# A change to a kernel

A Trainium2 kernel in raw Bass. Each change is traced through the code before it is run; then its result is given, and at the end why.

## The inputs

From the reference program:

~~~python
D_MODEL = 1024
BATCH = 1
SEQ = 256
DEPTH = 2
GRID_W = 64
CTX_LEN = 256
EPS = 1e-6
N_HEADS = 8
HEAD_DIM = 64
V_DIM = 2 * HEAD_DIM
QK_W = N_HEADS * 2 * HEAD_DIM
ATTN_W = N_HEADS * V_DIM
ROPE_HALF = HEAD_DIM // 2
ROPE_BASE = 10000.0
Q_BLOCK = 128
POOL_SIZES = (2, 4, 8, 16)
N_POOL_GROUPS = 4
POOL_W = D_MODEL
POOL_G = POOL_W // N_POOL_GROUPS
CONV_W = D_MODEL
CONV_K = 3
N_BRANCH = 3
N_MOD = 6
N_KEYS = 128
N_EXPERTS = N_KEYS * N_KEYS
PEER_HEADS = 8
PEER_TOPK = 16
PEER_QDIM = 256
PEER_HALF = PEER_QDIM // 2
PEER_CHUNK = 128
Q_OFF = 0
K_OFF = Q_OFF + QK_W
V_OFF = K_OFF + QK_W
POOL_OFF = V_OFF + ATTN_W
CIN_OFF = POOL_OFF + POOL_W
CB_OFF = CIN_OFF + CONV_W
CC_OFF = CB_OFF + CONV_W
GATE_OFF = CC_OFF + CONV_W
IN_W = GATE_OFF + N_BRANCH * D_MODEL
RET_HEADS = (3 * D_MODEL // 8) // HEAD_DIM
MOBA_HEADS = (3 * D_MODEL // 8) // HEAD_DIM
CONV_GROUPS = (D_MODEL // 4) // HEAD_DIM
RET_WIDTH = RET_HEADS * HEAD_DIM
MOBA_WIDTH = MOBA_HEADS * HEAD_DIM
def setup_inputs(seed=0):
    out = dict(first_inputs(seed))
    for name, value in second_inputs(seed + 1).items():
        if name != "x":
            out[name + "_2"] = value
    return out
def setup_inputs(seed=0):
    import zlib
    import numpy as np
    out = dict(_drawn_inputs(seed))
    spreads = {}
    factors = {'q_norm_g': 4.801,
     'k_norm_g': 4.751,
     'attn_norm_g': 3.327,
     'pool_scale': 2.853,
     'ffn1_norm_2': 4.408,
     'mix_norm_2': 2.769,
     'conv_b_2': 3.161,
     'conv_ln_g_2': 34.615,
     'conv_ln_b_2': 31.696,
     'ffn2_norm_2': 5.445,
     'final_norm_2': 7.434}
    for name, (base, spread) in spreads.items():
        noise = np.random.default_rng([zlib.crc32(name.encode()), seed]).standard_normal(out[name].shape)
        drawn = base * np.exp(spread * noise) if base else spread * noise
        out[name] = __import__('jax').numpy.asarray(drawn.astype(out[name].dtype))
    for name, factor in factors.items():
        out[name] = (out[name] * factor).astype(out[name].dtype)
    return out
~~~

## The kernel

This version passes the check below. Parts that the changes do not touch are left out, as marked.

~~~python
import math
from contextlib import ExitStack
import numpy as np
# ... lines 4 to 9 stand in the diff
ACT = mybir.ActivationFunctionType
X = mybir.AxisListType.X
D = 1024
TX = 256
KD = 8
NH = 8
EPS = 1e-6
POOL_OFF = 3072
CIN_OFF = 4096
CB_OFF = 5120
CC_OFF = 6144
GATE_OFF = 7168
DFF = 2816
FB = DFF // 128
# ... lines 24 to 30 left out
class Tok:
    def __init__(self, sem, need=False, count=0):
        self.sem, self.need, self.count = sem, need, count
class Engine:
    def __init__(self, sem):
        self.sem, self.ops, self.last = sem, [], None
# ... lines 37 to 39 left out
        self.last = tok
# ... lines 41 to 50 left out
        for _, _, _, _, tok, inc in self.ops:
# ... lines 52 to 56 left out
        for after, fn, args, kw, tok, inc in self.ops:
# ... lines 58 to 75 left out
class Slot:
    def __init__(self, ap, sem=None):
        self.ap, self.sem, self.count, self.free, self.held = ap, sem, 0, [], False
class Ring:
    def __init__(self, slots):
        self.slots, self.n = slots, 0
    def take(self):
        s = self.slots[self.n % len(self.slots)]
        self.n += 1
        return self.take() if s.held else s
def constants():
    t = np.arange(TX)
    ident = np.eye(128, dtype=np.float32)
    inv = (10000.0 ** (-np.arange(16, dtype=np.float64) / 16)).astype(np.float32)
    rows, cols = (t // 64).astype(np.float32), (t % 64).astype(np.float32)
    ang = np.concatenate([rows[:, None] * inv, cols[:, None] * inv], -1).astype(np.float64)
    rope = np.stack([np.cos(ang), np.sin(ang)], 1).astype(np.float32)
    pool = np.zeros((4, TX, TX), np.float32)
    for g, w in enumerate((2, 4, 8, 16)):
        lo, hi = w // 2, w - 1 - w // 2
# ... lines 96 to 102 left out
    mask = np.zeros((128, 256), np.float32)
# ... lines 104 to 106 left out
    misc = np.concatenate([ret, moba, np.arange(16)]).astype(np.float32)[None, :]
    return {
        "k_ident": ident,
        "k_rope": rope.reshape(TX, 64),
        "k_pool": pool.reshape(4 * TX, TX),
        "k_decay": decay.astype(np.float32).reshape(6 * TX, TX),
        "k_mask": mask,
        "k_misc": misc,
    }
def build(nc, I, out, taps=None):
    ctx = ExitStack()
    with ctx:
        def sb(name, shape, dt=F32):
            return ctx.enter_context(nc.sbuf_tensor(name, shape, dt))
        def sem(name):
            return ctx.enter_context(nc.semaphore(name))
        PE, AC, DV, SP, PO = (Engine(sem(f"s_{n}")) for n in ("pe", "act", "dve", "sp", "pool"))
        mm, tr = nc.tensor.matmul, nc.tensor.transpose
        act, copy = nc.scalar.activation, nc.scalar.copy
# ... lines 126 to 132 stand in the diff
            return BIG[:, at:at + b * D].rearrange("p (b n) -> p b n", b=b)
        class Place:
            pass
        first = Place()
        first.XT, first.QT, first.KT = by_col(0, 512), by_col(4096, 512), by_col(8192, 512)
        first.VV, first.MM, first.UU = by_tok(12288, 4), by_tok(16384, 4), by_tok(4096, 4)
        first.PL, first.CV, first.XC = first.KT, first.QT, first.XT
        second = Place()
        second.XT, second.QT, second.KT = by_col(0, 256), by_col(2048, 256), by_col(4096, 512)
        second.VV, second.MM, second.UU = by_tok(16384, 4), by_tok(12288, 2), by_tok(8192, 2)
        second.PL, second.CV, second.XC = by_col(10240, 256), by_col(8192, 256), by_col(10240, 256)
        second.AT, second.G0 = by_tok(8192, 2), by_tok(24576, 2)
# ... lines 145 to 167 stand in the diff
        gat = Ring([Slot(gbuf[:, i * 1024:(i + 1) * 1024], sem(f"s_g{i}")) for i in range(NG)])
        big = Ring([Slot(gbuf[:, i * 1024:(i + 1) * 1024]) for i in range(3)])
        tmp = Ring([Slot(gbuf[:, i * 512:(i + 1) * 512]) for i in range(6, 2 * NG)])
        wide = Ring([Slot(gbuf[:, i * 512:(i + 1) * 512]) for i in range(2 * NG)])
        side = Ring([Slot(sc[:, i * 512:(i + 1) * 512]) for i in range(4)] +
                    [Slot(BIG[:, 10240 + i * 512:10240 + (i + 1) * 512]) for i in range(4)])
        side4 = Ring(side.slots[0:4])
        sideb = Ring([Slot(BIG[:, 24576 + i * 1024:24576 + (i + 1) * 1024]) for i in range(2)])
        sts = Ring([Slot(st[:, i * 16:(i + 1) * 16]) for i in range(8)])
        small = [Slot(None, sem("s_small0"))]
        def new_small():
            small.append(Slot(None, sem(f"s_small{len(small)}")))
        def tap(name, ap, after):
            if taps is not None:
                s = Slot(None, sem("tap_" + name))
                d = nc.dram_tensor("tap_" + name, list(ap.shape), ap.dtype, kind="ExternalOutput").ap()
                taps.append(("tap_" + name, SP.dma(nc.sync.dma_start, s, d, ap, after=after)))
# ... lines 185 to 188 left out
        def fence():
            at = edge()
            for e in (PE, AC, DV):
                e.wait(at)
            return at
# ... lines 194 to 198 left out
        def load_small(dst, src, after=()):
            return SP.dma(nc.sync.dma_start, small[-1], dst, src, after=after)
        def load_w(src, rows, n):
            s = ring.take()
            dst = s.ap[:, 0:rows * n].rearrange("p (k n) -> p k n", k=rows)
            tok = SP.dma(nc.sync.dma_start, s, dst, src.rearrange("(k p) n -> p k n", p=128), after=s.free)
            return s, dst, tok
        def bc(ap, shape):
            return ap.to_broadcast(shape)
        t_id = load_small(ident[:, :], I["k_ident"])
        load_small(rope[:, :, :, :].rearrange("p b c f -> p b (c f)"),
                   I["k_rope"].rearrange("(b p) c -> p b c", p=128))
        load_small(mask[:, :], I["k_mask"])
        load_small(misc[:, :], I["k_misc"].to_broadcast([128, 56]))
        xr = I["x"].rearrange("a (b p) n -> p (a b) n", p=128)
        cr = I["ctx"].rearrange("a (b p) n -> p (a b) n", p=128)
        load_small(H[:, 0:2, :], xr)
        load_small(H[:, 2:4, :], cr)
        rows = sc[:, 0:1024]
        t_x = None
        for r0, n, src in ((0, 2, I["norm1_g"]), (2, 2, I["norm2_g"]), (4, 2, I["ffn1_norm_2"]), (6, 2, I["mix_norm_2"]),
                           (8, 2, I["ffn2_norm_2"]), (10, 1, I["c"]), (11, 1, I["c_ctx"].rearrange("(a n) -> a n", a=1)),
                           (12, 3, I["conv_w"][0]), (15, 3, I["conv_w"][1])):
            t_x = load_small(rows[r0:r0 + n, :], src)
# ... lines 223 to 229 stand in the diff
            t = PE(tr, b.ap[:, k * 18:(k + 1) * 18], rows[0:18, k * 128:(k + 1) * 128], ident[0:18, 0:18],
                   after=t_x)
        t_cols = AC(copy, cols[:, :, :], b.ap[:, 0:144].rearrange("p (k r) -> p k r", k=8), after=t)
        t1 = AC(act, cs[:, :, :], cols[:, :, CC:CC + 2], ACT.Sigmoid, after=t_cols)
        b.free = [t_cols]
        t_cs = DV(tt, cs[:, :, :], cs[:, :, :], cols[:, :, CC:CC + 2], ALU.mult, after=t1)
        t = DV(vcopy, posr, pos, after=t_x)
        b = ps.take()
        t = PE(tr, b.ap[:, 0:2], posr, ident[0:2, 0:2], after=t)
        t = DV(vcopy, posf[:, :], b.ap[:, 0:2], after=t)
        b.free = [t]
        for b2 in range(2):
            a0, a1 = ang[:, b2, 0, :], ang[:, b2, 1, :]
            t = DV(ts, a0, misc[:, 0:40], posf[:, b2:b2 + 1], None, ALU.mult, after=t)
            t = DV(ts, a1, a0, 1.0 / (2 * math.pi), MAGIC, ALU.mult, ALU.add, after=t)
            t = DV(ts, a1, a1, -MAGIC, None, ALU.add, after=t)
            for c in (TWO_PI_A, TWO_PI_B, TWO_PI_C):
                t = DV(stt, a0, a1, -c, a0, ALU.mult, ALU.add, after=t)
# ... lines 248 to 250 left out
            t = DV(ts, a1, a1, -1.0, HALF_PI, ALU.mult, ALU.add, after=t)
            t = AC(act, a0, a0, ACT.Sin, after=t)
            t = AC(act, a1, a1, ACT.Sin, after=t)
        t_ang = t
        def rstd(dst, ss, n, after):
            t = DV(ts, dst, ss, 1.0 / n, EPS, ALU.mult, ALU.add, after=after)
            t = AC(act, dst, dst, ACT.Sqrt, after=t)
            return DV(recip, dst, dst, after=t)
        def square_sum(tb, n, after):
            b = ps.take()
            t = AC(act, b.ap, H[:, tb, n * 512:(n + 1) * 512], ACT.Square, accum_out=ssq[:, tb, n:n + 1],
# ... lines 262 to 268 stand in the diff
            r = v.ap[:, 0:hi - lo]
            t = DV(tt, r, ssq[:, lo:hi, 0], ssq[:, lo:hi, 1], ALU.add, after=[sums, v.free, h_ready])
            for tb in tbs:
                t_ss[tb], t_rs[tb] = [], t
            t_r = rstd(r, r, D, t)
            for tb in tbs:
                s = (bufs or big).take()
                dg = s.ap[:, 0:128]
                t = DV(ts, dg, ident[:, :], v.ap[:, tb - lo:tb - lo + 1], None, ALU.mult, after=[t_r, s.free])
                v.free = [t]
                yield
                for half in range(2):
                    b = ps.take()
                    for j in range(4):
                        k = half * 4 + j
                        t2 = PE(mm, b.ap[:, j * 128:(j + 1) * 128], H[:, tb, k * 128:(k + 1) * 128], dg,
                                start=True, stop=True, after=[t, b.free, h_ready])
                    ev = []
                    yield
                    for j in range(4):
                        k = half * 4 + j
                        o, i = XT[:, k, (tb - t0) * 128:(tb - t0 + 1) * 128], b.ap[:, j * 128:(j + 1) * 128]
                        if half:
                            if shift is None:
                                ev.append(DV(ts, o, i, scale(k, tb), None, ALU.mult, after=t2))
                            else:
                                ev.append(DV(ts, o, i, scale(k, tb), shift(k, tb), ALU.mult, ALU.add, after=t2))
                        elif shift is None:
# ... lines 297 to 302 stand in the diff
        def gemm(bank, parts, after):
            n = len(parts)
            for i, (l, r) in enumerate(parts):
                t = PE(mm, bank, l, r, start=(i == 0), stop=(i == n - 1), after=after if i == 0 else ())
            return t
        def evac_copy(i, dst, src, after):
            if i % 2:
                return DV(vcopy, dst, src, after=after)
            return AC(copy, dst, src, after=after)
        def modulation(l, at, out):
            mrow = BIG[0:2, 4096:4096 + 6144]
            new_small()
            t_b = load_small(mrow, I["b_mod"][l:l + 1, :].to_broadcast([2, 6144]), after=at)
            for n in range(12):
                s, w, tw = load_w(I["w_mod"][l][:, n * 512:(n + 1) * 512], 8, 512)
                b = ps.take()
                t = gemm(b.ap[0:2, :], [(cs[:, k, :], w[:, k, :]) for k in range(8)], [tw, t_cs, b.free])
# ... lines 320 to 344 left out
        def head_norm(b, t_b, nh, w, gain, dst, after=(), bufs=None):
# ... lines 346 to 375 left out
        def qkv(l, L, XT, ns, tbs, t_xt, toks, bufs, t0=0):
            wl = I["w_in"][l]
# ... lines 378 to 388 left out
            for n in ns:
                s, w, tw = load_w(wl[:, n * 512:(n + 1) * 512], 8, 512)
                for tb in tbs:
# ... lines 392 to 408 left out
                    src = s1
                    yield
                    if tb < 2:
# ... lines 412 to 416 left out
                        src = s2
# ... lines 418 to 421 left out
        def attention(l, L, t_in):
            QT, KT, VV, MM = L.QT, L.KT, L.VV, L.AT
            hand_over(wide)
            def scores(u):
                u.v = sts.take()
                u.e, ts_ = [], []
                bs = []
# ... lines 429 to 441 left out
            def combine(u):
                v, (e0, e1), nk = u.v, u.e, u.nk
                t = DV(recip, v.ap[:, 2:4], v.ap[:, 2:4], after=u.t)
                t0 = DV(tt, v.ap[:, 3:4], v.ap[:, 3:4], lam[:, l:l + 1], ALU.mult, after=[t, t_lam])
# ... lines 446 to 469 left out
            def norm(qb, t):
# ... lines 471 to 479 left out
                t = DV(tt, m3, m3, bc(arow[:, :].unsqueeze(1), [128, 8, 128]), ALU.mult, after=[t, t_qkg])
            units = []
            for qb in (range(4) if l == 0 else range(2)):
                for h in range(NH):
                    u = Place()
                    u.qb, u.h, u.k0 = qb, h, 0 if qb < 2 else 256
                    u.nk = 512 - u.k0
                    units.append(u)
            arow8 = Slot(sc[:, 0:1024])
            arow8.free = edge()
            n = len(units)
            for i in range(n + 3):
                for lag, stage in ((0, scores), (2, turn), (3, values), (1, combine)):
# ... lines 493 to 499 stand in the diff
            NT = ntb * 128
            ns = ntb // 2
            wl = I["w_in"][l]
            ups = []
            for n in range(2):
                s, w, tw = load_w(wl[:, POOL_OFF + n * 512:POOL_OFF + (n + 1) * 512], 8, 512)
                for tb in range(ntb):
                    b = ps.take()
                    t = gemm(b.ap, [(XT[:, k, tb * 128:(tb + 1) * 128], w[:, k, :]) for k in range(8)],
                             [tw, t_xt, b.free])
                    yield
                    t2 = evac_copy(0, UU[:, tb, n * 512:(n + 1) * 512], b.ap, [t, at])
                    b.free = [t2]
                    ups.append(t2)
                s.free = [t]
            s, w, tw = load_w(I["k_pool"], 8, 256)
# ... lines 516 to 531 left out
            for hh in range(2):
# ... lines 533 to 535 left out
                for j in range(4):
                    cb = hh * 4 + j
                    bs = []
# ... lines 539 to 566 left out
            for n in range(2):
                nn = slice(n * 512, (n + 1) * 512)
                for br in range(3):
                    s, w, tw = load_w(wl[:, GATE_OFF + br * 1024 + n * 512:GATE_OFF + br * 1024 + (n + 1) * 512], 8, 512)
                    if br == 1:
                        s2, w2, _ = load_w(I["pool_w"][l].rearrange("g c d -> (g c) d"), 8, 256)
                        scale = s2.ap[:, 2048:3072]
# ... lines 574 to 577 left out
                    for tb in range(ntb):
                        tk = slice(tb * 128, (tb + 1) * 128)
# ... lines 580 to 618 left out
        def mixer_end(l, L, t_gate):
            XT, MM = L.XT, L.MM
# ... lines 621 to 623 left out
            xts = []
# ... lines 625 to 643 left out
        def project(wt, XT, tbs, xts, l, t_gate):
            hts = []
            for n in range(2):
                nn = slice(n * 512, (n + 1) * 512)
                s, w, tw = load_w(wt[:, nn], 8, 512)
                g, tg = None, None
                for tb in tbs:
                    if tb % 2 == 0 and t_gate is not None:
                        g, tg = gate_to_sb(l, 2, n, tb // 2, t_gate)
                    b = ps.take()
                    t = gemm(b.ap, [(XT[:, k, tb * 128:(tb + 1) * 128], w[:, k, :]) for k in range(8)],
                             [tw, xts, b.free])
                    s.free = [t]
                    if t_gate is None:
                        t = DV(tt, H[:, tb, nn], b.ap, H[:, tb, nn], ALU.add, after=t)
                        b.free = [t]
                    else:
                        m = tmp.take()
                        t = DV(tt, m.ap, b.ap, g.ap, ALU.mult, after=[t, tg, m.free])
                        b.free = [t]
                        g.free = [t]
                        t = DV(tt, H[:, tb, nn], H[:, tb, nn], m.ap, ALU.add, after=t)
                        m.free = [t]
                    hts.append(t)
                    square_sum(tb, n, t)
            return hts
        XN = by_tok(12288, 4)
        KY = BIG[:, 16384:18432].rearrange("p (c k) -> p c k", c=16)
        SS = BIG[:, 18432:20480].rearrange("p (c k) -> p c k", c=16)
        ACCB = BIG[:, 20480:21504]
        o = [21504]
        def small_f(n, dt=F32):
            a = BIG[:, o[0]:o[0] + n]
            o[0] += n
            assert o[0] <= 24576
            return a.bitcast(dt) if dt != F32 else a
        v16, i16, i16f = small_f(256), small_f(256, U32), small_f(256)
        tsc, posu, au, bu = small_f(128), small_f(128, U32), small_f(128, U32), small_f(128, U32)
# ... lines 682 to 688 stand in the diff
            fence()
            ntb = 4 if l == 0 else 2
            NT = ntb * 128
            PQ = BIG[:, 4096:4096 + 16 * NT].rearrange("p (c t) -> p c t", c=16)
            for tb in range(ntb):
                for half in range(2):
                    b = ps.take()
                    for j in range(4):
                        k = half * 4 + j
                        t = PE(tr, b.ap[:, j * 128:(j + 1) * 128], XT[:, k, tb * 128:(tb + 1) * 128], ident[:, :],
                               after=[b.free, t_xt])
                    t = evac_copy(half, XN[:, tb, half * 512:(half + 1) * 512], b.ap, t)
                    b.free = [t]
            s, w, tw = load_w(I["peer_keys"][l].rearrange("h i k d -> (h i k) d"), 16, 128)
            for c4 in range(4):
                b = ps.take()
# ... lines 705 to 709 left out
            for n in range(4):
                s, w, tw = load_w(I["peer_wq"][l][:, n * 512:(n + 1) * 512], 8, 512)
# ... lines 712 to 722 left out
        def route(l, PQ, tb):
# ... lines 724 to 781 left out
            g3 = gw.rearrange("p (h k) -> p h k", h=8)
# ... lines 783 to 792 left out
        def experts(l, tb, t_gate, out):
# ... lines 794 to 821 left out
            for n in range(2):
                nn = slice(n * 512, (n + 1) * 512)
                b, tg = gate_rows(l, 5, n, tb // 2, t_gate)
                t2 = DV(tt, ACCB[:, nn], ACCB[:, nn], b.ap, ALU.mult, after=[t, tg])
                b.free = [t2]
                t = DV(tt, H[:, tb, nn], H[:, tb, nn], ACCB[:, nn], ALU.add, after=t2)
                square_sum(tb, n, t)
            out.append(t)
        def run(gen):
            for _ in gen:
                pass
        def weave(main, other, every):
            n = 0.0
            for _ in main:
                n += 1
                while n >= every:
                    n -= every
                    next(other, None)
            run(other)
# ... lines 841 to 897 stand in the diff
            t_c = load_small(sc[0:31, 0:256], I["conv_w_2"][l], after=at)
            t_c = load_small(sc[31:32, 0:256], I["conv_b_2"][l:l + 1, :], after=at)
            load_small(sc[:, 256:512], I["conv_ln_g_2"][l:l + 1, :].to_broadcast([128, 256]), after=at)
            t_ln = load_small(sc[:, 512:768], I["conv_ln_b_2"][l:l + 1, :].to_broadcast([128, 256]), after=at)
            b = ps.take()
            for cb in range(2):
                t = PE(tr, b.ap[:, cb * 32:(cb + 1) * 32], sc[0:32, cb * 128:(cb + 1) * 128], ident[0:32, 0:32],
                       after=[b.free, t_ln])
# ... lines 906 to 914 stand in the diff
                    for j in range(3):
                        t = PE(tr, b.ap[:, j * 128:(j + 1) * 128], Z[:, tb, z0 + j * 128:z0 + (j + 1) * 128],
                               ident[:, :], after=[b.free, t4])
                    t = evac_copy(0, RT[:, q, :, tb * 128:(tb + 1) * 128],
                                  b.ap[:, 0:384].rearrange("p (j t) -> p j t", j=3), [t, at])
                    b.free = [t]
                    t_rt.append(t)
            def rotated(tb):
                cosr, sinr = ang[:, tb, 1, 0:32], ang[:, tb, 0, 0:32]
                cosm, sinm = ang[:, tb, 1, 32:40], ang[:, tb, 0, 32:40]
                out = []
                for (z0, w, cosx, sinx) in ((0, 32, cosr, sinr), (1536, 8, cosm, sinm)):
                    a, c = big.take(), big.take()
                    zz = Z[:, tb, z0:z0 + 768].rearrange("p (h w) -> p h w", h=12)[:, :, 0:2 * w]
# ... lines 929 to 933 left out
                    cb_ = bc(cosx.unsqueeze(1).unsqueeze(1), sh)
                    sb_ = bc(sinx.unsqueeze(1).unsqueeze(1), sh)
                    t1 = DV(tt, m1, z4, cb_, ALU.mult, after=[tz_[tb], a.free, t_ang])
                    t2 = DV(tt, m2, z4, sb_, ALU.mult, after=[c.free])
                    t3 = DV(tt, z4[:, :, 0, :], m1[:, :, 0, :], m2[:, :, 1, :], ALU.subtract, after=[t1, t2])
                    t4 = DV(tt, z4[:, :, 1, :], m1[:, :, 1, :], m2[:, :, 0, :], ALU.add, after=[t1, t2])
                    a.free = c.free = [t3, t4]
                    out += [t3, t4]
# ... lines 942 to 971 stand in the diff
            pad = pd.ap[:, 0:572].rearrange("p (c t) -> p c t", c=2)
            tz = DV(nc.vector.memset, pd.ap[:, 0:572], 0.0, after=pd.free)
            t = DV(tt, pad[:, :, 30:286], bs[0][0].ap.rearrange("p (c t) -> p c t", c=2),
                   sg.ap[:, 0:512].rearrange("p (c t) -> p c t", c=2), ALU.mult, after=[t, tz, bs[0][1]])
            bs[0][0].free = [t]
            tcv = []
            def taps31(t):
                for k in range(31):
                    for cb in range(2):
                        y = cv.ap[:, cb * 256:(cb + 1) * 256]
                        src = pad[:, cb, k:k + 256]
                        if k == 0:
                            tcv.append(DV(ts, y, src, CB31[:, cb, 0:1], CB31[:, cb, 31:32], ALU.mult, ALU.add,
                                          after=[t, cv.free, t_cw]))
                        else:
                            tcv[cb] = DV(stt, y, src, CB31[:, cb, k:k + 1], y, ALU.mult, ALU.add, after=tcv[cb])
# ... lines 988 to 1100 left out
            t = DV(tt, y2, y2, bc(sc[:, 256:512].unsqueeze(1), [128, 2, 256]), ALU.mult, after=[t, t_ln])
            t = DV(tt, y2, y2, bc(sc[:, 512:768].unsqueeze(1), [128, 2, 256]), ALU.add, after=t)
            s2.free = [t]
            t = AC(act, YM[:, 0:2, 768:1024], y2, ACT.Silu, after=[t, at])
            s1.free = [t]
            at = fence()
            if l == 0:
                tap("ym", YM[:, 0:2, :], edge())
            xts = []
            for tb in range(2):
                for half in range(2):
                    b = ps.take()
                    for j in range(4):
# ... lines 1114 to 1124 stand in the diff
            lam_init = 0.8 - 0.6 * math.exp(-0.3 * l)
            new_small()
            load_small(lv, I["lam_vecs"][l:l + 1].rearrange("a b c -> a (b c)").to_broadcast([128, 256]), after=at)
            load_small(qkg[:, 0, :], I["q_norm_g"][l:l + 1, :].to_broadcast([128, 64]), after=at)
            load_small(qkg[:, 1, :], I["k_norm_g"][l:l + 1, :].to_broadcast([128, 64]), after=at)
            t = load_small(arow[:, :], I["attn_norm_g"][l:l + 1, :].to_broadcast([128, 128]), after=at)
            t_g = DV(ts, arow[:, :], arow[:, :], 1.0 - lam_init, None, ALU.mult, after=t)
            l3 = lv.rearrange("p (a b c) -> p a b c", a=2, b=2)
            t = DV(tt, l3[:, :, 0, :], l3[:, :, 0, :], l3[:, :, 1, :], ALU.mult, after=t)
            t = DV(red, lam[:, 2:4], l3[:, :, 0, :], X, ALU.add, after=t)
            t = AC(act, lam[:, 2:4], lam[:, 2:4], ACT.Exp, after=t)
            t = DV(tt, lam[:, 3:4], lam[:, 3:4], lam[:, 2:3], ALU.subtract, after=t)
            return t_g, DV(ts, lam[:, l:l + 1], lam[:, 3:4], -lam_init, None, ALU.add, after=t)
        def colA(l, j):
            return lambda k, tb: modA[:, l, j, k, tb // 2:tb // 2 + 1]
        def colB(l, j):
            return lambda k, tb: modd[:, l, 3 * j, k, tb // 2:tb // 2 + 1]
        L = first
        t_mod, xts, t_qkv, last, hts = [], [], [], [], []
        for tb in range(4):
            for n in range(2):
                square_sum(tb, n, t_x)
        at = fence()
        run(modulation(0, at, t_mod))
        at = fence()
# ... lines 1150 to 1156 left out
        at = fence()
        run(mixer(0, L, xts, at, big, tmp, last))
        hts = mixer_end(0, L, t_mod)
        tap("h1", H[:, :, :], edge())
        fence()
        xts = []
# ... lines 1163 to 1168 left out
        L = second
        at = fence()
        t_mod1, xts, t_qkv, last = [], [], [], []
        def ahead():
# ... lines 1173 to 1178 left out
            for e in (PE, AC, DV):
                e.wait(xts)
# ... lines 1181 to 1186 left out
        run(norm_T(L.XC, range(2, 4), colA(1, 0), colB(1, 0), hc, xtc, t0=2))
        for q in wide.slots:
            q.free = xtc
        run(qkv(1, L, L.XC, range(2, 6), range(2, 4), xtc, t_qkv, wide, t0=2))
        attention(1, L, t_qkv)
        t = None
        for tb in range(2):
            t = DV(tt, L.AT[:, tb, :], L.AT[:, tb, :], L.G0[:, tb, :], ALU.mult, after=last)
            t = DV(tt, L.MM[:, tb, :], L.MM[:, tb, :], L.AT[:, tb, :], ALU.add, after=[t])
        hts = mixer_end(1, L, t_mod1)
        fence()
        xts = []
        run(norm_T(L.XT, range(2), colA(1, 1), colB(1, 1), hts, xts))
        PQ = peer_prep(1, L.XT, xts)
        h_ready = []
        run(route(1, PQ, 0))
        weave(experts(1, 0, t_mod1, h_ready), route(1, PQ, 1), 1.5)
# ... lines 1204 to 1217 stand in the diff
                         after=at)
        s_out = Slot(None, sem("s_out"))
        t_out = None
        for tb in range(2):
            s, v = big.take(), sts.take()
            t = DV(tt, v.ap[:, 1:2], ssq[:, tb, 0:1], ssq[:, tb, 1:2], ALU.add, after=[t_ss[tb], v.free])
            t = rstd(v.ap[:, 1:2], v.ap[:, 1:2], D, t)
            t = DV(stt, s.ap, H[:, tb, :], v.ap[:, 1:2], sc[:, 0:1024], ALU.mult, ALU.mult, after=[t, t_f])
            t_out = SP.dma(nc.sync.dma_start, s_out, out[0, tb * 128:(tb + 1) * 128, :], s.ap, after=t)
        SP.wait([t_out] + [t for _, t in taps or []])
        engines = (PE, AC, DV, SP, PO)
        for e in engines:
            e.number()
        block = ctx.enter_context(nc.Block())
        @block.tensor
        def _(eng):
            PE.emit(eng)
        @block.scalar
        def _(eng):
            AC.emit(eng)
        @block.vector
        def _(eng):
            DV.emit(eng)
        @block.gpsimd
        def _(eng):
            PO.emit(eng)
        @block.sync
        def _(eng):
# ... lines 1246 to 1269 left out
~~~

## The check

Each version is built for the chip and then run in the instruction-level simulator with its race detector on. The run must end, and the outputs must be finite and agree with the reference within bounds. A version can fail by a data race, a semaphore race, a deadlock, NaN or inf, wrong values, a read of memory that it has not written, or a refusal by the build. The simulator fills memory that was never written with NaN and refuses most reads of bytes that still belong to an earlier tile.

## Change 1, to the kernel above

~~~diff
--- before.py
+++ after.py
@@ -4,6 +4,7 @@
 import concourse.bass as bass
 from concourse import mybir
 F32 = mybir.dt.float32
+R32 = mybir.dt.float32r
 U32 = mybir.dt.uint32
 I32 = mybir.dt.int32
 ALU = mybir.AluOpType
@@ -126,7 +127,29 @@
         tt, ts, stt = nc.vector.tensor_tensor, nc.vector.tensor_scalar, nc.vector.scalar_tensor_tensor
         red, recip, vcopy = nc.vector.tensor_reduce, nc.vector.reciprocal, nc.vector.tensor_copy
         H = sb("H", [128, 4, D])
-        BIG = sb("BIG", [128, 26624])
+        wbuf = sb("wbuf", [128, 3 * 4096])
+        gbuf = sb("gbuf", [128, 6 * 1024])
+        sc = sb("sc", [128, 2048])
+        ident = sb("ident", [128, 128])
+        rope = sb("rope", [128, 2, 2, 32])
+        mask = sb("mask", [128, 256])
+        misc = sb("misc", [128, 56])
+        cols = sb("cols", [128, 8, 18])
+        modd = sb("modd", [128, 2, 6, 8, 2])
+        modA = sb("modA", [128, 2, 2, 8, 2])
+        cs = sb("cs", [128, 8, 2])
+        qkg = sb("qkg", [128, 2, 64])
+        lam = sb("lam", [128, 4])
+        ssq = sb("ssq", [128, 4, 2])
+        t_ss, t_rs = [[] for _ in range(4)], [None] * 4
+        ang = sb("ang", [128, 2, 2, 40])
+        st = sb("st", [128, 128])
+        posf = sb("posf", [128, 2])
+        arow = sb("arow", [128, 128])
+        idx = sb("idx", [128, 3, 128], U32)
+        CB31 = sb("CB31", [128, 2, 32])
+        scope = ExitStack()
+        BIG = scope.enter_context(nc.sbuf_tensor("BIG", [128, 26624], F32))
         def by_col(at, t):
             return BIG[:, at:at + 8 * t].rearrange("p (k t) -> p k t", k=8)
         def by_tok(at, b):
@@ -145,23 +168,6 @@
         first.AT = first.MM
         XT2 = second.XT
         NW, NG = 3, 6
-        wbuf = sb("wbuf", [128, NW * 4096])
-        gbuf = sb("gbuf", [128, NG * 1024])
-        sc = sb("sc", [128, 2048])
-        ident = sb("ident", [128, 128])
-        rope = sb("rope", [128, 2, 2, 32])
-        mask = sb("mask", [128, 256])
-        misc = sb("misc", [128, 56])
-        cols = sb("cols", [128, 8, 18])
-        modd = sb("modd", [128, 2, 6, 8, 2])
-        modA = sb("modA", [128, 2, 2, 8, 2])
-        cs = sb("cs", [128, 8, 2])
-        qkg = sb("qkg", [128, 2, 64])
-        lam = sb("lam", [128, 4])
-        ssq = sb("ssq", [128, 4, 2])
-        t_ss, t_rs = [[] for _ in range(4)], [None] * 4
-        ang = sb("ang", [128, 2, 2, 40])
-        st = sb("st", [128, 128])
         banks = [ctx.enter_context(nc.psum_tensor(f"ps{i}", [128, 512], F32)) for i in range(8)]
         ps = Ring([Slot(b[:, :]) for b in banks])
         ring = Ring([Slot(wbuf[:, i * 4096:(i + 1) * 4096], sem(f"s_w{i}")) for i in range(NW)])
@@ -223,7 +229,6 @@
         N1, N2, F1, MX, F2, CC, CW = 0, 2, 4, 6, 8, 10, 12
         pos = sc[0:2, 1024:1152].bitcast(I32)
         posr = sc[0:2, 1152:1280]
-        posf = sb("posf", [128, 2])
         t_x = load_small(pos, I["positions_2"].rearrange("a (b p) -> (a b) p", p=128))
         b = ps.take()
         for k in range(8):
@@ -262,7 +267,7 @@
                    after=[after, b.free, t_rs[tb]])
             b.free = [t]
             t_ss[tb].append(t)
-        def norm_T(XT, tbs, scale, shift, h_ready, toks, bufs=None, t0=0):
+        def norm_T(XT, tbs, scale, shift, h_ready, toks, bufs=None, t0=0, XL=None):
             lo, hi = tbs[0], tbs[-1] + 1
             sums = [t_ss[tb] for tb in tbs]
             v = sts.take()
@@ -297,6 +302,12 @@
                             ev.append(AC(act, o, i, ACT.Copy, scale=scale(k, tb), after=t2))
                         else:
                             ev.append(AC(act, o, i, ACT.Identity, bias=shift(k, tb), scale=scale(k, tb), after=t2))
+                    if XL is not None:
+                        for j in range(4):
+                            k = half * 4 + j
+                            tk = slice((tb - t0) * 128, (tb - t0 + 1) * 128)
+                            ev.append(DV(stt, XL[:, k, tk], b.ap[:, j * 128:(j + 1) * 128], scale(k, tb),
+                                         XT[:, k, tk].bitcast(F32), ALU.mult, ALU.subtract, after=ev[0:4]))
                     b.free = ev
                     toks += ev
                 s.free = [t2]
@@ -493,7 +504,6 @@
                     if 0 <= i - lag < n:
                         stage(units[i - lag])
             hand_over(big, tmp)
-        arow = sb("arow", [128, 128])
         def mixer(l, L, t_xt, at, bufs2, bufs1, last):
             XT, UU, PL, CV, MM = L.XT, L.UU, L.PL, L.CV, L.MM
             ntb = 4 if l == 0 else 2
@@ -682,7 +692,6 @@
         af, bf, mx8 = small_f(128), small_f(128), small_f(16)
         e1v, e2v = af, bf
         gates, hid, x2, wv = small_f(512), small_f(128), small_f(128), small_f(128)
-        idx = sb("idx", [128, 3, 128], U32)
         vmax, vidx, vrep = nc.vector.max, nc.vector.max_index, nc.vector.match_replace
         t_idx, t_gates = [None] * 4, [None] * 4
         def peer_prep(l, XT, t_xt):
@@ -841,57 +850,105 @@
         def both(*gens):
             for g in gens:
                 yield from g
-        GU = BIG[:, 4096:4096 + FB * 256].rearrange("p (f t) -> p f t", f=FB)
-        def ffn(gain, wg, wu, wd, h_ready):
-            at = fence()
-            XT, xts = XT2, []
-            run(norm_T(XT, range(2), lambda k, tb: cols[:, k, gain:gain + 1], None, h_ready, xts))
-            gts = []
+        class Pieces:
+            def __init__(self):
+                self.todo, self.ready, self.raw = [], [], {}
+            def add(self, key, src, rows, n, cut, last):
+                self.todo.append((key, src, rows, n, cut, last))
+            def fill(self):
+                key, src, rows, n, (k0, k1, c0, c1), last = self.todo.pop(0)
+                if key not in self.raw:
+                    self.raw[key] = load_w(src, rows, n)
+                s, w, tw = self.raw[key]
+                p = pairs.take()
+                m = (k1 - k0) * (c1 - c0)
+                hi = p.hi[:, 0:m].rearrange("p (k n) -> p k n", k=k1 - k0)
+                lo = p.lo[:, 0:m].rearrange("p (k n) -> p k n", k=k1 - k0)
+                t = AC(copy, hi, w[:, k0:k1, c0:c1], after=[tw, p.free])
+                t = DV(tt, lo, w[:, k0:k1, c0:c1], hi.bitcast(F32), ALU.subtract, after=t)
+                if last:
+                    s.free = [t]
+                    del self.raw[key]
+                self.ready.append((p, hi, lo, t))
+            def next(self):
+                if not self.ready:
+                    self.fill()
+                got = self.ready.pop(0)
+                while self.todo and len(self.ready) < len(pairs.slots) - 1:
+                    self.fill()
+                return got
+        pieces = Pieces()
+        def plan_ffn(wg, wu, wd, name):
             for n0 in range(0, DFF, 512):
                 m = min(512, DFF - n0)
-                a = load_w(wg[:, n0:n0 + m], 8, m)
-                c = load_w(wu[:, n0:n0 + m], 8, m)
                 for jp in range(0, m // 128, 2):
-                    bs = []
-                    for s, w, tw in (a, c):
-                        b = ps.take()
+                    for i, w in enumerate((wg, wu)):
                         for j in (jp, jp + 1):
-                            t = gemm(b.ap[:, (j - jp) * 256:(j - jp + 1) * 256],
-                                     [(w[:, k, j * 128:(j + 1) * 128], XT[:, k, 0:256]) for k in range(8)],
-                                     [tw, xts, b.free])
-                        s.free = [t]
-                        bs.append((b, t))
-                    g = tmp.take()
-                    t = AC(act, g.ap, bs[0][0].ap, ACT.Silu, after=[bs[0][1], g.free])
-                    bs[0][0].free = [t]
-                    f = n0 // 128 + jp
-                    t = DV(tt, GU[:, f:f + 2, :], bs[1][0].ap.rearrange("p (f t) -> p f t", f=2),
-                           g.ap.rearrange("p (f t) -> p f t", f=2), ALU.mult, after=[t, bs[1][1], at])
-                    bs[1][0].free = [t]
-                    g.free = [t]
-                    gts.append(t)
+                            pieces.add((name, i, n0), w[:, n0:n0 + m], 8, m, (0, 8, j * 128, (j + 1) * 128),
+                                       (j + 1) * 128 == m)
+            for n in range(2):
+                for k0, kn in ((0, 8), (8, 8), (16, 6)):
+                    for kk in range(0, kn, 2):
+                        pieces.add((name, n, k0, 0), wd[k0 * 128:(k0 + kn) * 128, n * 512:(n + 1) * 512], kn, 512,
+                                   (kk, kk + 2, 0, 512), kk + 2 == kn)
+        def plan_mix(wi, wo, name):
+            for n in (0, 1, 4, 5, 2, 3, 6):
+                for kk in range(0, 8, 2):
+                    pieces.add((name, n), wi[:, n * 384:(n + 1) * 384], 8, 384, (kk, kk + 2, 0, 384), kk == 6)
+            for j in range(4):
+                pieces.add((name, 7), wi[:, 2688:3200], 8, 512, (0, 8, j * 128, (j + 1) * 128), j == 3)
+            for n in range(2):
+                for kk in range(0, 8, 2):
+                    pieces.add((name, 8 + n), wo[:, n * 512:(n + 1) * 512], 8, 512, (kk, kk + 2, 0, 512), kk == 6)
+        def three(bank, parts, start, stop, after):
+            n = len(parts)
+            for i, ((lh, ll), (rh, rl)) in enumerate(parts):
+                PE(mm, bank, lh, rh, start=(start and i == 0), stop=False, after=after if i == 0 else ())
+                PE(mm, bank, lh, rl, start=False, stop=False)
+                t = PE(mm, bank, ll, rh, start=False, stop=(stop and i == n - 1))
+            return t
+        def ffn(gain, h_ready):
+            xts = []
+            run(norm_T(XH, range(2), lambda k, tb: cols[:, k, gain:gain + 1], None, h_ready, xts, XL=XL))
+            gts = []
+            for f in range(0, FB, 2):
+                bs = []
+                for _ in range(2):
+                    b = ps.take()
+                    for j in range(2):
+                        p, hi, lo, tw = pieces.next()
+                        t = three(b.ap[:, j * 256:(j + 1) * 256],
+                                  [((hi[:, k, :], lo[:, k, :]), (XH[:, k, :], XL[:, k, :])) for k in range(8)],
+                                  True, True, [tw, xts, b.free])
+                        p.free = [t]
+                    bs.append((b, t))
+                g = tmp.take()
+                t = AC(act, g.ap, bs[0][0].ap, ACT.Silu, after=[bs[0][1], g.free])
+                bs[0][0].free = [t]
+                t = DV(tt, g.ap, bs[1][0].ap, g.ap, ALU.mult, after=[t, bs[1][1]])
+                bs[1][0].free = [t]
+                g3 = g.ap.rearrange("p (f t) -> p f t", f=2)
+                t = AC(copy, GH[:, f:f + 2, :], g3, after=[t])
+                t = DV(tt, GL[:, f:f + 2, :], g3, GH[:, f:f + 2, :].bitcast(F32), ALU.subtract, after=[t])
+                g.free = [t]
+                gts.append(t)
             hts = []
             for n in range(2):
                 nn = slice(n * 512, (n + 1) * 512)
                 bb = [ps.take(), ps.take()]
-                for k0, kn in ((0, 8), (8, 8), (16, 6)):
-                    s, w, tw = load_w(wd[k0 * 128:(k0 + kn) * 128, nn], kn, 512)
+                for k in range(0, FB, 2):
+                    p, hi, lo, tw = pieces.next()
                     for tb in range(2):
-                        for k in range(kn):
-                            t = PE(mm, bb[tb].ap, GU[:, k0 + k, tb * 128:(tb + 1) * 128], w[:, k, :],
-                                   start=(k0 + k == 0), stop=(k0 + k == FB - 1), after=[tw, gts, bb[tb].free])
-                        if k0 == 16:
+                        tk = slice(tb * 128, (tb + 1) * 128)
+                        t = three(bb[tb].ap, [((GH[:, k + q, tk], GL[:, k + q, tk]), (hi[:, q, :], lo[:, q, :]))
+                                              for q in range(2)], k == 0, k + 2 == FB, [tw, gts, bb[tb].free])
+                        if k + 2 == FB:
                             t2 = DV(stt, H[:, tb, nn], bb[tb].ap, 0.5, H[:, tb, nn], ALU.mult, ALU.add, after=t)
                             hts.append(t2)
                             bb[tb].free = [t2]
                             square_sum(tb, n, t2)
-                    s.free = [t]
+                    p.free = [t]
             return hts
-        Z = BIG[:, 4096:4096 + 2 * 2688].rearrange("p (b n) -> p b n", b=2)
-        RT = BIG[:, 16384:16384 + 3072].rearrange("p (q j t) -> p q j t", q=4, j=3)
-        YM = by_tok(12288, 2)
-        CB31 = sb("CB31", [128, 2, 32])
-        DEC = None
         def mix2(l, h_ready):
             at = fence()
             new_small()
@@ -906,9 +963,8 @@
             t_cw = AC(copy, CB31[:, :, :], b.ap[:, 0:64].rearrange("p (c k) -> p c k", c=2), after=t)
             b.free = [t_cw]
             gain = MX + l
-            XT, xts = XT2, []
-            run(norm_T(XT, range(2), lambda k, tb: cols[:, k, gain:gain + 1], None, h_ready, xts))
-            wl = I["w_in_2"][l]
+            xts = []
+            run(norm_T(XH, range(2), lambda k, tb: cols[:, k, gain:gain + 1], None, h_ready, xts, XL=XL))
             def turned(tb, t4):
                 for q, z0 in enumerate((0, 384, 1536, 1920)):
                     b = ps.take()
@@ -942,30 +998,34 @@
                 return out
             tz_, t_rt, t_rot = [[], []], [], []
             for n in (0, 1, 4, 5, 2, 3, 6):
-                s, w, tw = load_w(wl[:, n * 384:(n + 1) * 384], 8, 384)
                 if n == 2:
                     t_rot = [rotated(0), rotated(1)]
                 if n == 6:
                     turned(0, t_rot[0])
                     turned(1, t_rot[1])
-                for tb in range(2):
-                    b = ps.take()
-                    t = gemm(b.ap[:, 0:384], [(XT[:, k, tb * 128:(tb + 1) * 128], w[:, k, :]) for k in range(8)],
-                             [tw, xts, b.free])
+                bb = [ps.take(), ps.take()]
+                for kk in range(0, 8, 2):
+                    p, hi, lo, tw = pieces.next()
+                    for tb in range(2):
+                        tk = slice(tb * 128, (tb + 1) * 128)
+                        t = three(bb[tb].ap[:, 0:384],
+                                  [((XH[:, kk + q, tk], XL[:, kk + q, tk]), (hi[:, q, :], lo[:, q, :]))
+                                   for q in range(2)], kk == 0, kk == 6, [tw, xts, bb[tb].free])
+                    p.free = [t]
+                for tb, b in enumerate(bb):
                     t2 = evac_copy(0, Z[:, tb, n * 384:(n + 1) * 384], b.ap[:, 0:384], [t, at])
                     b.free = [t2]
                     tz_[tb].append(t2)
-                s.free = [t]
-            s, w, tw = load_w(wl[:, 2688:3200], 8, 512)
             bs = []
             for pair in range(2):
                 b = ps.take()
                 for j in range(2):
-                    jj = pair * 2 + j
-                    t = gemm(b.ap[:, j * 256:(j + 1) * 256],
-                             [(w[:, k, jj * 128:(jj + 1) * 128], XT[:, k, 0:256]) for k in range(8)], [tw, b.free])
+                    p, hi, lo, tw = pieces.next()
+                    t = three(b.ap[:, j * 256:(j + 1) * 256],
+                              [((hi[:, k, :], lo[:, k, :]), (XH[:, k, :], XL[:, k, :])) for k in range(8)],
+                              True, True, [tw, b.free])
+                    p.free = [t]
                 bs.append((b, t))
-            s.free = [t]
             sg, pd, cv = big.take(), big.take(), big.take()
             t = AC(act, sg.ap[:, 0:512], bs[1][0].ap, ACT.Sigmoid, after=[bs[1][1], sg.free])
             bs[1][0].free = [t]
@@ -1114,11 +1174,29 @@
                         k = half * 4 + j
                         t = PE(tr, b.ap[:, j * 128:(j + 1) * 128], YM[:, tb, k * 128:(k + 1) * 128], ident[:, :],
                                after=[b.free])
-                    t = evac_copy(half, XT[:, half * 4:half * 4 + 4, tb * 128:(tb + 1) * 128],
-                                  b.ap.rearrange("p (j t) -> p j t", j=4), t)
+                    o = (slice(None), slice(half * 4, half * 4 + 4), slice(tb * 128, (tb + 1) * 128))
+                    b3 = b.ap.rearrange("p (j t) -> p j t", j=4)
+                    t = AC(copy, XH[o], b3, after=t)
+                    t = DV(tt, XL[o], b3, XH[o].bitcast(F32), ALU.subtract, after=t)
                     b.free = [t]
                     xts.append(t)
-            return project(I["w_out_2"][l], XT2, range(2), xts, l, None)
+            hts = []
+            for n in range(2):
+                nn = slice(n * 512, (n + 1) * 512)
+                bb = [ps.take(), ps.take()]
+                for kk in range(0, 8, 2):
+                    p, hi, lo, tw = pieces.next()
+                    for tb in range(2):
+                        tk = slice(tb * 128, (tb + 1) * 128)
+                        t = three(bb[tb].ap, [((XH[:, kk + q, tk], XL[:, kk + q, tk]), (hi[:, q, :], lo[:, q, :]))
+                                              for q in range(2)], kk == 0, kk == 6, [tw, xts, bb[tb].free])
+                        if kk == 6:
+                            t2 = DV(tt, H[:, tb, nn], bb[tb].ap, H[:, tb, nn], ALU.add, after=t)
+                            hts.append(t2)
+                            bb[tb].free = [t2]
+                            square_sum(tb, n, t2)
+                    p.free = [t]
+            return hts
         for e in (PE, AC, DV):
             e.wait([t_x, t_id])
         def layer_rows(l, lv, at):
@@ -1204,14 +1282,32 @@
         run(experts(1, 1, t_mod1, h_ready))
         tap("h3", H[:, :, :], edge())
         hand_over(gat, big, tmp)
+        scope.close()
+        XH, XL = sb("XH", [128, 8, 256], R32), sb("XL", [128, 8, 256], R32)
+        phi, plo = sb("phi", [128, 4, 1024], R32), sb("plo", [128, 4, 1024], R32)
+        pairs = Ring([Slot(None) for _ in range(4)])
+        for i, p in enumerate(pairs.slots):
+            p.hi, p.lo = phi[:, i, :], plo[:, i, :]
+        with ExitStack() as gated:
+            GH = gated.enter_context(nc.sbuf_tensor("GH", [128, FB, 256], R32))
+            GL = gated.enter_context(nc.sbuf_tensor("GL", [128, FB, 256], R32))
+        Z = sb("Z", [128, 2, 2688])
+        RT = sb("RT", [128, 4, 3, 256])
+        YM = sb("YM", [128, 2, 1024])
         for l in range(2):
-            h_ready = ffn(F1 + l, I["ffn1_wg_2"][l], I["ffn1_wu_2"][l], I["ffn1_wd_2"][l], h_ready)
+            plan_ffn(I["ffn1_wg_2"][l], I["ffn1_wu_2"][l], I["ffn1_wd_2"][l], (l, 0))
+            plan_mix(I["w_in_2"][l], I["w_out_2"][l], (l, 1))
+            plan_ffn(I["ffn2_wg_2"][l], I["ffn2_wu_2"][l], I["ffn2_wd_2"][l], (l, 2))
+        for l in range(2):
+            fence()
+            h_ready = ffn(F1 + l, h_ready)
             if l == 0:
                 tap("g1", H[:, 0:2, :], edge())
             h_ready = mix2(l, h_ready)
             if l == 0:
                 tap("g2", H[:, 0:2, :], edge())
-            h_ready = ffn(F2 + l, I["ffn2_wg_2"][l], I["ffn2_wu_2"][l], I["ffn2_wd_2"][l], h_ready)
+            fence()
+            h_ready = ffn(F2 + l, h_ready)
         at = fence()
         new_small()
         t_f = load_small(sc[:, 0:1024], I["final_norm_2"].rearrange("(a n) -> a n", a=1).to_broadcast([128, 1024]),
~~~

### Trace

1. Hunks in order.
 - `R32` is added.
 - The small tensors, `wbuf`, `gbuf`, `arow`, `idx`, `posf` and `CB31` move ahead of `BIG`, and `BIG` enters its own `scope`.
 - `norm_T` gains `XL` and writes a residual from the same PSUM bank.
 - `Pieces` converts chunks of ring `wbuf` into `pairs` slots (`phi`, `plo`). `plan_ffn` and `plan_mix` fix the order of the chunks.
 - `three` issues three matmuls per term.
 - `ffn`, and the projections in `mix2`, use hi/lo operands.
 - `scope.close()` precedes XH, XL, phi, plo, the GH/GL pair, and Z, RT, YM in the space of that pair. Two `fence()` calls are in the loop.

2. Space, first phase, in fp32 words: H 4096, wbuf 12288, gbuf 6144, sc 2048, ident 128, rope 128, mask 256, misc 56, cols 144, modd 192, modA 64, cs 16, qkg 128, lam 4, ssq 8, ang 160, st 128, posf 2, arow 128, idx 384, CB31 64. These total 26566. With BIG at 26624 the total is 53190 words, or 212760 bytes. The Trainium skill's SBUF page gives 224 KiB less 16 KiB scratch, or about 208 KiB. The few spare bytes cover rounding lam and posf up to 32 bytes (16 + 24). The printed set of tensors is the same as before; only the order differs.

3. Space, second phase: XH and XL take 4096, phi and plo 8192, GH and GL 2 × 5632 = 11264, together 23552 words, below 26624. Z, RT and YM take 5376 + 3072 + 2048 = 10496, which fits in the released GH/GL space. BIG is the last printed SBUF tensor when it is closed, so even a stack allocator can release it.

4. Can old readers of BIG meet new writers? `fence()` at the top of the loop makes PE, AC and DV wait on `edge()` before the first `norm_T` or `fill`. The first `fill` comes inside `ffn`, after that fence. DMAs issued there go to `wbuf`, which is not in BIG. Whether omitted lines of `mix2` still name BIG cannot be seen.

5. GH/GL share bytes with Z, RT and YM. ffn1 reads GH on PE. `mix2` begins with `at = fence()` and only then writes Z. After `mix2`, the loop's new `fence()` precedes ffn2, which writes GH without a wait on `at`. For l=1 the top fence does the same. All three crossings are fenced. The prefetch writes only `phi` and `plo`, so it may run over a crossing.

6. Does the order of pieces match its use? For n0=0 the plan gives wg j0, j1, wu j0, j1, wg j2, j3, wu j2, j3. `ffn` at f=0 uses gate j0, j1, then up j0, j1; f=2 uses the rest. The last trip is n0=2560, m=256, f=20: jp=0 only, and `(j + 1) * 128 == m` holds at j=1. For wd, chunks of 8, 8 and 6 rows give 4+4+3 = 11 pieces per n, and `range(0, FB, 2)` has 11 trips. In the mixer, seven projections of 4 pieces, 4 conv pieces and 2×4 output pieces match the loops, including the order 0,1,4,5,2,3,6. Sizes are 8·128 = 1024, 2·512 = 1024 and 2·384 = 768, within a 1024 slot.

7. Is a pair slot overwritten while in use? The first `next()` fills slot 0, pops it, then fills 1, 2, 3. The caller sets `p.free = [t]` for slot 0. The second `next()` pops 1 and fills slot 0 again with `after=[tw, p.free]`. A middle trip repeats this: the popped slot and three ready ones are all four. Each consumer sets `p.free` before its next call. The t for tb=1 covers tb=0, because the tensor page says matmuls complete in program order.

8. Raw ring of three: wg in A, wu in B, next wg in C, next wu in A. A's last piece set `s.free = [t]` before that take. The DV subtraction waits for the AC copy, so t covers both readers of the piece, and earlier pieces precede it on DV with their own AC waits. In this loop no live slot is taken.

9. Can another user of `ring` take a live raw slot? After the last conv piece is popped, three pieces of key (name, 8) are ready, and its fourth waits in an unreleased slot until the first output piece is popped. `k_decay` must be loaded somewhere in omitted lines. One or two `load_w` calls use the other two slots safely; a third would get the live slot with an old `free`. One slot holds all of the decay (12·256 = 3072), but the call is left out, so this remains unresolved.

10. Operand values. In `norm_T`, AC or DV writes XH from the bank, and `DV(stt, XL..., scale, XT.bitcast(F32), mult, subtract, after=ev[0:4])` computes product minus hi. `ev[0:4]` are exactly the four hi writes of this half, and `b.free = ev` then includes the residual reads. Only one tensor input is in PSUM. Outputs there are 4-byte SBUF words. hi·hi + hi·lo + lo·hi leaves only lo·lo out, a second-order term.

11. Gate product: DV multiplies `bs[1]` by g in place, AC copies to GH after it, and DV subtracts GH from g3 after AC. `gts` holds the final token, so both halves are complete before PE reads them. g.free is that same last read.

12. PSUM groups: `three` clears only for `start and i == 0`. For the two halves of one bank, the first group has ended before the second clears the bits, and its data stay. The interleaved tb groups sit in separate `bb` banks, with start at kk=0 and stop at kk=6 (k+2==22 in ffn). Widths 256, 384 and 512 fit a bank. The Z evacuation waits for the tb=1 token, which follows tb=0. `square_sum` takes further ring banks under their `free`.

13. The output projection rewrites XH and XL. The fence after YM orders the earlier PE reads of XH. AC writes XH, then DV writes XL after it, then `b.free` and `xts` take the DV token. Shapes are [128,4,128] on every operand.

14. Is the float32r use legal? Every hi and lo tile is declared R32 and written as R32 by AC or DV, so both sides of each matmul have one dtype. Subtractions read hi as F32. The Trainium skill does not say more about producers of float32r. Transposes keep fp32 sources.

15. Deadlock: every `after` names a token already created, on PE, AC, DV and SP alike, and fills are emitted before their consumers. The waits therefore point backward in one common order.

16. Weighing: no printed line gives a fault. The riskiest new access is the write of GH and GL over Z, RT and YM in ffn2, closed by the `fence()` before `ffn(F2 + l, h_ready)`. The remaining doubt is a left-out user of `ring` or BIG within `mix2`, and the builder's treatment of released handles. The forecast is that the version passes.

Verdict before the run: it passes the check (chance of passing: 75 in 100).

### Result

The version passed the check.

## Why change 1 passed

A near version failed with a data race:

~~~text
PsumBankConflict: PSUM bank conflict (core 0): DVE READ(ps6) and the earlier Activation READ(ps6) both use PSUM bank 6, partitions 0-31, and nothing orders them: the earlier instruction is Activation instruction #566 and engine DVE is only synchronized with Activation instructions through #563.
Prior Instruction I-12006 : ACT Activation out=[dt.float32r@XH_set+768:[[2048, 128], [1, 128]]] in=[dt.float32@ps6_set+384:[[512, 128], [1, 128]], 0, dt.float32@cols_set+58:[[144, 128], [1, 1]], 0] func=ActivationFunctionType.Copy  update:S[s_act]++1
[cut]
~~~

From that version to this one:

~~~diff
--- before.py
+++ after.py
@@ -308,5 +308,5 @@
                             tk = slice((tb - t0) * 128, (tb - t0 + 1) * 128)
                             ev.append(DV(stt, XL[:, k, tk], b.ap[:, j * 128:(j + 1) * 128], scale(k, tb),
-                                         XT[:, k, tk].bitcast(F32), ALU.mult, ALU.subtract, after=ev[j]))
+                                         XT[:, k, tk].bitcast(F32), ALU.mult, ALU.subtract, after=ev[0:4]))
                     b.free = ev
                     toks += ev
~~~

The place most easily broken is the residual pass added to `norm_T`. For half 0 the four hi parts of one bank are evacuated by four ScalarE activations, one per j. The VectorE residual then reads the same bank `b.ap`. The residual for j needs only `ev[j]` for its data, but its bank is shared by all four activations. `after=ev[0:4]` makes VectorE wait until all four are done.

The near version waited on `ev[j]`. Its message shows ScalarE #566 reading ps6 at offset 384 into XH at 768, so j=3 and k=3, while VectorE is synchronized only through #563. That is the j=0 activation, three earlier, so the VectorE read is likely the j=0 residual (its own instruction is cut from the message). Columns differ, yet the bank is the same.

The rule comes from the message and from the Trainium skill's PSUM page: two engines on one bank and 32-partition quadrant collide, read against read included. The page says a chip raises `PSUM_COLLISION` and colliding readers mostly get wrong data.

In half 1 the hi writes are on VectorE too, so both reads share one engine. `b.free = ev` covers the residual reads before the bank is reused.

The trace in hindsight. Step 10 decided it, but only in part. It says `ev[0:4]` are "exactly the four hi writes of this half", yet uses this for data order and never asks whether two engines read one bank together, which is what the wait prevents.

Step 5 is false in "For l=1 the top fence does the same" and "All three crossings": the top fence separates ffn2 from ffn1, both on GH, while GH and Z alternate four times over two layers, fenced by `mix2`'s own fence and the one before ffn2. Its "The prefetch writes only `phi` and `plo`" is also false: `fill` calls `load_w`, whose DMA writes `wbuf`. That buffer is outside the shared space, so the conclusion stands. The totals in steps 2 and 3 recount correctly.

Steps 4 and 9 rested on left-out lines. The pass settles both for the simulator, along with the float32r doubt of step 14.

To carry over. When a second engine is made to read a PSUM bank that another engine evacuates in several instructions, check that it waits for all of them, not only the one that produced its own operand.
